# Staging slots, semaphore values, and load order of the adaLN weight units, with a new schedule for the DVE units

A Trainium2 kernel in raw Bass, reviewed for correctness before it was run.

## The reference

~~~python
import jax, jax.numpy as jnp
from jax import lax
import numpy as np
D_MODEL = 2048
BATCH = 1
SEQ = 256
DEPTH = 1
CHUNK = 64
MIX_WIDTH = D_MODEL
RET_HEADS = 4
RET_DIM = MIX_WIDTH // 2 // RET_HEADS
RET_WIDTH = RET_HEADS * RET_DIM
ATT_Q_HEADS = 16
ATT_KV_HEADS = 2
ATT_GROUP = ATT_Q_HEADS // ATT_KV_HEADS
ATT_DIM = (MIX_WIDTH - RET_WIDTH) // ATT_Q_HEADS
ATT_WIDTH = ATT_Q_HEADS * ATT_DIM
ATT_KV_WIDTH = ATT_KV_HEADS * ATT_DIM
WINDOW = 128
WINDOW_CHUNKS = WINDOW // CHUNK
D_FF = 5632
CONV_WIDTH = 3
RET_ROT_BASE = 10000.0
EPS = 1e-6
IN_WIDTH = 4 * RET_WIDTH + ATT_WIDTH + 2 * ATT_KV_WIDTH
N_MOD = 6
kernel_name = "hybrid_retention_swa_convglu_adaln"
def rms_norm(x, g):
    xf = x.astype(jnp.float32)
    y = xf * lax.rsqrt(jnp.mean(xf * xf, axis=-1, keepdims=True) + EPS)
    return (y * g.astype(jnp.float32)).astype(x.dtype)
def modulate(h, shift, scale):
    return h * (1.0 + scale[:, None, :]) + shift[:, None, :]
def rotate_pairs(x, cos, sin):
    x1 = x[..., 0::2]
    x2 = x[..., 1::2]
    c = cos[None, :, None, :].astype(x.dtype)
    s = sin[None, :, None, :].astype(x.dtype)
    return jnp.stack([x1 * c - x2 * s, x1 * s + x2 * c], axis=-1).reshape(x.shape)
def retention(q, k, v, g):
    B, S, _ = q.shape
    NC = S // CHUNK
    q = q.reshape(B, S, RET_HEADS, RET_DIM)
    k = k.reshape(B, S, RET_HEADS, RET_DIM)
    v = v.reshape(B, S, RET_HEADS, RET_DIM)
    pos = jnp.arange(S, dtype=jnp.float32)
    freq = RET_ROT_BASE ** (-jnp.linspace(0.0, 1.0, RET_DIM // 2, dtype=jnp.float32))
    ang = pos[:, None] * freq[None, :]
    cos, sin = jnp.cos(ang), jnp.sin(ang)
    q = rotate_pairs(q, cos, sin)
    k = rotate_pairs(k, cos, sin) * (RET_DIM ** -0.5)
    log_gamma = jnp.log(1.0 - 2.0 ** (-5.0 - jnp.arange(RET_HEADS, dtype=jnp.float32)))
    idx = jnp.arange(CHUNK, dtype=jnp.float32)
    intra_decay = jnp.exp(log_gamma[:, None, None] * jnp.abs(idx[:, None] - idx[None, :]))
    k_decay = jnp.exp(log_gamma[:, None] * (CHUNK - 1 - idx)[None, :])
    q_decay = jnp.exp(log_gamma[:, None] * (idx + 1.0)[None, :])
    chunk_decay = jnp.exp(log_gamma * CHUNK)
    qc = q.reshape(B, NC, CHUNK, RET_HEADS, RET_DIM)
    kc = k.reshape(B, NC, CHUNK, RET_HEADS, RET_DIM)
    vc = v.reshape(B, NC, CHUNK, RET_HEADS, RET_DIM)
    scores = jnp.einsum('bnchd,bnmhd->bnhcm', qc, kc) * intra_decay
    intra = jnp.einsum('bnhcm,bnmhe->bnche', scores, vc)
    def step(state, inp):
        qn, kn, vn = inp
        cross = jnp.einsum('bchd,hc,bhde->bche', qn, q_decay, state)
        kv = jnp.einsum('bchd,hc,bche->bhde', kn, k_decay, vn)
        state = state * chunk_decay[None, :, None, None] + kv
        return state, cross
    state0 = jnp.zeros((B, RET_HEADS, RET_DIM, RET_DIM), jnp.float32)
    xs = (jnp.moveaxis(qc, 1, 0), jnp.moveaxis(kc, 1, 0), jnp.moveaxis(vc, 1, 0))
    _, cross = lax.scan(step, state0, xs)
    o = intra.astype(jnp.float32) + jnp.moveaxis(cross, 0, 1)
    o = o.reshape(B, S, RET_HEADS, RET_DIM)
    o = o * lax.rsqrt(jnp.mean(o * o, axis=-1, keepdims=True) + EPS)
    o = o.reshape(B, S, RET_WIDTH).astype(g.dtype)
    return jax.nn.silu(g) * o
def shift_chunks(t, s):
    if s == 0:
        return t
    return jnp.concatenate([jnp.zeros_like(t[:, :s]), t[:, :-s]], axis=1)
def window_sink_attention(q, k, v, sinks):
    B, S, _ = q.shape
    NC = S // CHUNK
    qc = q.reshape(B, NC, CHUNK, ATT_KV_HEADS, ATT_GROUP, ATT_DIM) * (ATT_DIM ** -0.5)
    kc = k.reshape(B, NC, CHUNK, ATT_KV_HEADS, ATT_DIM)
    vc = v.reshape(B, NC, CHUNK, ATT_KV_HEADS, ATT_DIM)
    shifts = list(range(WINDOW_CHUNKS - 1, -1, -1))
    kw = jnp.concatenate([shift_chunks(kc, s) for s in shifts], axis=2)
    vw = jnp.concatenate([shift_chunks(vc, s) for s in shifts], axis=2)
    key_shift = jnp.repeat(jnp.array(shifts, jnp.int32), CHUNK)
    valid = (jnp.arange(NC, dtype=jnp.int32)[:, None] - key_shift[None, :]) >= 0
    s = jnp.einsum('bncKgd,bnmKd->bnKgcm', qc, kw).astype(jnp.float32)
    s = jnp.where(valid[None, :, None, None, None, :], s, -jnp.inf)
    sink = sinks.astype(jnp.float32).reshape(ATT_KV_HEADS, ATT_GROUP)[None, None, :, :, None, None]
    m = jnp.maximum(jnp.max(s, axis=-1, keepdims=True), sink)
    p = jnp.exp(s - m)
    denom = jnp.sum(p, axis=-1, keepdims=True) + jnp.exp(sink - m)
    p = (p / denom).astype(v.dtype)
    o = jnp.einsum('bnKgcm,bnmKd->bncKgd', p, vw)
    return o.reshape(B, S, ATT_WIDTH)
def conv_glu(h, w_up, w_conv, b_conv, w_down):
    u = h @ w_up
    a, b = jnp.split(u, 2, axis=-1)
    a = lax.conv_general_dilated(
        a, w_conv[:, None, :], window_strides=(1,), padding=[(CONV_WIDTH - 1, 0)],
        dimension_numbers=('NWC', 'WIO', 'NWC'), feature_group_count=D_FF) + b_conv
    return (jax.nn.silu(a) * b) @ w_down
def setup_inputs(seed: int = 0) -> dict:
    key = jax.random.key(seed)
    ks = jax.random.split(key, 20)
    f32 = jnp.float32
    n = lambda k, shape, s: jax.random.normal(k, shape, f32) * s
    return {
        "x": n(ks[0], (BATCH, SEQ, D_MODEL), 1.0),
        "c": n(ks[1], (BATCH, D_MODEL), 1.0),
        "w_ada": n(ks[2], (DEPTH, D_MODEL, N_MOD * D_MODEL), 0.5 * D_MODEL ** -0.5),
        "b_ada": n(ks[3], (DEPTH, N_MOD * D_MODEL), 0.02),
        "g_mix": 1.0 + n(ks[4], (DEPTH, D_MODEL), 0.05),
        "w_in": n(ks[5], (DEPTH, D_MODEL, IN_WIDTH), D_MODEL ** -0.5),
        "b_in": n(ks[6], (DEPTH, IN_WIDTH), 0.02),
        "sinks": n(ks[7], (DEPTH, ATT_Q_HEADS), 1.0),
        "w_out": n(ks[8], (DEPTH, MIX_WIDTH, D_MODEL), MIX_WIDTH ** -0.5),
        "g_ffn": 1.0 + n(ks[9], (DEPTH, D_MODEL), 0.05),
        "w_up": n(ks[10], (DEPTH, D_MODEL, 2 * D_FF), D_MODEL ** -0.5),
        "w_conv": n(ks[11], (DEPTH, CONV_WIDTH, D_FF), CONV_WIDTH ** -0.5),
        "b_conv": n(ks[12], (DEPTH, D_FF), 0.02),
        "w_down": n(ks[13], (DEPTH, D_FF, D_MODEL), D_FF ** -0.5),
        "w_final_ada": n(ks[14], (D_MODEL, 2 * D_MODEL), 0.5 * D_MODEL ** -0.5),
        "b_final_ada": n(ks[15], (2 * D_MODEL,), 0.02),
        "g_final": 1.0 + n(ks[16], (D_MODEL,), 0.05),
    }
def reference(x, c, w_ada, b_ada, g_mix, w_in, b_in, sinks, w_out, g_ffn,
              w_up, w_conv, b_conv, w_down, w_final_ada, b_final_ada, g_final):
    split_at = [RET_WIDTH, 2 * RET_WIDTH, 3 * RET_WIDTH, 4 * RET_WIDTH,
                4 * RET_WIDTH + ATT_WIDTH, 4 * RET_WIDTH + ATT_WIDTH + ATT_KV_WIDTH]
    c_act = jax.nn.silu(c)
    for l in range(DEPTH):
        mod = c_act @ w_ada[l] + b_ada[l]
        sh1, sc1, gt1, sh2, sc2, gt2 = jnp.split(mod, N_MOD, axis=-1)
        h = modulate(rms_norm(x, g_mix[l]), sh1, sc1)
        proj = h @ w_in[l] + b_in[l]
        rq, rk, rv, rg, aq, ak, av = jnp.split(proj, split_at, axis=-1)
        ret = retention(rq, rk, rv, rg).astype(x.dtype)
        att = window_sink_attention(aq, ak, av, sinks[l])
        mix = jnp.concatenate([ret, att], axis=-1) @ w_out[l]
        x = x + gt1[:, None, :] * mix
        h = modulate(rms_norm(x, g_ffn[l]), sh2, sc2)
        x = x + gt2[:, None, :] * conv_glu(h, w_up[l], w_conv[l], b_conv[l], w_down[l])
    fmod = c_act @ w_final_ada + b_final_ada
    f_shift, f_scale = jnp.split(fmod, 2, axis=-1)
    return modulate(rms_norm(x, g_final), f_shift, f_scale)
_drawn_inputs = setup_inputs
def setup_inputs(seed=0):
    import zlib
    import numpy as np
    out = dict(_drawn_inputs(seed))
    spreads = {}
    factors = {'g_mix': 4.289, 'b_in': 6.597, 'sinks': 8.0, 'g_ffn': 3.695, 'b_conv': 8.0}
    for name, (base, spread) in spreads.items():
        noise = np.random.default_rng([zlib.crc32(name.encode()), seed]).standard_normal(out[name].shape)
        drawn = base * np.exp(spread * noise) if base else spread * noise
        out[name] = __import__('jax').numpy.asarray(drawn.astype(out[name].dtype))
    for name, factor in factors.items():
        out[name] = (out[name] * factor).astype(out[name].dtype)
    return out
~~~

## The kernel before

This version passed the check below.

Parts that the change does not touch are left out, as marked.

~~~python
from contextlib import ExitStack
import numpy as np
import concourse.bass as bass
from concourse import mybir
F32 = mybir.dt.float32
F32R = mybir.dt.float32r
ALU = mybir.AluOpType
ACT = mybir.ActivationFunctionType
P = 128
D, S, FF = 2048, 256, 5632
CHUNK = 64
KT = D // P
TT = S // P
RH, RD = 4, 256
AH, AKV, AD = 16, 2, 64
FT = FF // P
EPS = 1e-6
GW = 1024
RING = 4
COL_RQ, COL_RK, COL_RV, COL_RG, COL_AQ, COL_AK = (i * GW for i in range(6))
AKV_W = 2 * AKV * AD
AK_TILES = GW // AKV_W
STAGE_K = ((0, 1), (2, 3), (4, 5, 6, 7), (8, 9, 10, 11), (12, 13, 14, 15))
AQ_STEPS = (0, 2, 6, 8, 12, 15, 18, 21, 24, 27, 30, 33, 38, 39, 40, 41)
AK_STEPS = (36, 37, 42, 43)
SPILL_STEPS = (((1,), (3,), (4,), (5,)), ((7,), (9,), (10,), (11,)),
               ((13, 14), (16, 17), (19, 20), (22, 23)), ((25, 26), (28, 29), (31, 32), (34, 35)),
               ((44, 45), (46, 47), (48, 49), (50, 51)))
SPILL_BANK = ((5, 6) * 4, (5, 6) * 4, (5, 6) * 4, (5, 6) * 4, (5, 6, 3, 4) * 2)
STEP_P0 = 42
STEP_RV, STEP_RG, STEP_WO0, STEP_WO1, STEP_UP = (52 + KT * i for i in range(5))
P_RV, P_RG, P_WO = STEP_RV - STEP_P0, STEP_RG - STEP_P0, STEP_WO0 - STEP_P0
UG = FF // (GW // 4)
STEP_DN = STEP_UP + UG * KT // 2
STEPS = STEP_DN + 2 * FT
LOOP = 8
Y_PARTS = ((0, 0, GW), (0, GW, D), (1, 0, GW), (1, GW, GW + 512), (1, GW + 512, D))
ADA_PAIRS = 4
JOB_SH2, JOB_SC2, JOB_GT1, JOB_GT2, JOB_FSC, JOB_FSH = 4, 6, 8, 10, 12, 14
JOBS = 16
JOB_DVE = JOB_SH2 + 1
PE_SLOTS = (7, 8)
PAIR_AT = (0, 3, 6, 9, 12, 15, 18, 21)
P_SUMS = 24
AQ_BANK, AK_BANK, RV_BANKS, RG_BANKS, RET_BANK = (0, 1, 2, 4), 3, (5, 6, 3, 4), (7, 3, 5, 6), 4
FRONT_SLOTS, DVE_FIRST = 6, 8
ADA_BANK, FIRST_BANKS = (None, 7, 3, 7, 7), (7, 3)
UNIT_STEPS = ((19, 20, 23, 24), (31, 32, 34), (38, 39, 39, 40, 41, 41), range(42, 48), (49, 51, 53, 54), range(55, 66), (66, 66, 67, 67, 68, 69),
              (72, 72, 73, 74, 75, 76, 77, 77, 78, 79, 79, 80, 81, 82, 83), (84, 87, 87, 88), range(91, 98),
              (100, 101, 102, 103, 104, 105, 107, 108, 109), (111, 112, 113, 114, 115))
AHEAD_6 = range(16, 38)
UNITS = [step for group in UNIT_STEPS for step in group]
def build(nc, x, c, w_ada, b_ada, g_mix, w_in, b_in, sinks, w_out, g_ffn, w_up, w_conv, b_conv,
          w_down, w_final_ada, b_final_ada, g_final, rot, decay, masks, eye, out):
    ctx = ExitStack()
    with ctx:
        def sb(name, shape, dt=F32):
            return ctx.enter_context(nc.sbuf_tensor(name, shape, dt))
        def sem(name):
            return ctx.enter_context(nc.semaphore(name))
        raw = sb("raw", [P, RING, 2 * GW])
        whi = sb("whi", [P, RING, GW], F32R)
        wlo = sb("wlo", [P, RING, GW], F32R)
        hh = sb("hh", [P, KT, 2, S], F32R)
        hhi, hlo = hh[:, :, 0, :], hh[:, :, 1, :]
        ada_raw = sb("ada_raw", [P, RING, GW])
        acc = sb("acc", [P, 4, GW])
        xb = sb("xb", [P, TT, D])
        gate = sb("gate", [P, D])
        arena = sb("arena", [P, 12288])
        ident = sb("ident", [P, P])
        ones = sb("ones", [P, P])
        c_act = sb("c_act", [P, KT])
        c_pad = sb("c_pad", [P, KT, 32])
        pick = sb("pick", [P, 2])
        g_col = sb("g_col", [P, 2, KT])
        conv_col = sb("conv_col", [P, 2 * FT])
        conv_col2 = sb("conv_col2", [P, 2 * FT + 10])
        rqk_col = sb("rqk_col", [P, 2, 8])
        mod_col = sb("mod_col", [P, 4, KT])
        sink_b = sb("sink_b", [P, AH])
        ssq = sb("ssq", [P, 16])
        rstd = sb("rstd", [P, 8])
        smx = sb("smx", [P, 6, 16])
        aqT = arena[:, 0:2048].rearrange("p (i s) -> p i s", s=S)
        k2 = arena[:, 2048:2560].rearrange("p (i s) -> p i s", s=S)
        av = [arena[:, c:c + P] for c in (2560, 2560 + P, 10752)]
        cs = arena[:, 2816:3328].rearrange("p (i s) -> p i s", s=S)
        probs = arena[:, 3328:5376].rearrange("p (h k) -> p h k", k=2 * P)
        p0, p1 = probs[:, :, 0:P], probs[:, :, P:2 * P]
        dec = arena[:, 5376:6400].rearrange("p (h k) -> p h k", k=S)
        rows = arena[:, 3328:3328 + 4 * 256].rearrange("p (i n) -> p i n", n=256)
        qT = arena[:, 6400:8448].rearrange("p (h e s) -> p h e s", e=2, s=S)
        kT = arena[:, 8448:10496].rearrange("p (h e s) -> p h e s", e=2, s=S)
        qk_flat = [arena[:, c:c + D].rearrange("p (h n) -> p h n", h=RH) for c in (6400, 8448)]
        sT, o_sb = qk_flat
        qk_part = [a.rearrange("p (h n) -> p h n", h=RH) for a in (xb[:, 0, :], gate[:, :])]
        ada_more = [arena[:, c:c + GW] for c in (0, GW, 4352, 4352 + GW, 10880)]
        xT = arena[:, 6400:10496].rearrange("p (k s) -> p k s", s=S)
        mask = arena[:, 10496:10752]
        pT = probs
        avT = arena[:, 12032:12032 + S]
        mod_tmp = arena[:, 11520:12032].rearrange("p (i s) -> p i s", s=S)
        rot_tmp = xb[:, 0, :].rearrange("p (i h s) -> p i h s", i=2, s=S)
        v_sb = xb[:, 0, :].rearrange("p (t e) -> p t e", t=TT)
        g_sb = gate[:, :].rearrange("p (t e) -> p t e", t=TT)
        xn1 = raw[:, 2:4, :]
        xn = arena[:, 0:4096].rearrange("p (t n) -> p t n", t=TT)
        actT = arena[:, 0:FT * S]
        glu_tmp = arena[:, FT * S:FT * S + 4 * S].rearrange("p (i s) -> p i s", s=S)
        glu_in = gate[:, 0:4 * S].rearrange("p (i s) -> p i s", s=S)
        g_fin = acc[:, 2:4, :].rearrange("p a n -> p (a n)")
        fsc_row = arena[:, 0:D]
        x_gain = arena[:, 0:D].rearrange("p (t n) -> p t n", t=TT)
        res1_tmp, res2_tmp = (a.rearrange("p i s -> p (i s)") for a in (mod_tmp, glu_tmp[:, 0:2, :]))
        ps = ctx.enter_context(nc.psum_tensor("ps", [P, 8, 512], F32))
        x_in = [sem(f"x_in{t}") for t in range(TT)]
        rows_in = sem("rows_in")
        const_in = sem("const_in")
        rot_in = sem("rot_in")
        late_in = sem("late_in")
        cact_in = sem("cact_in")
# ... lines 123 to 133 left out
        acc_zero = sem("acc_zero")
        ada_acc = sem("ada_acc")
        ada_pe = sem("ada_pe")
        ada_rows = sem("ada_rows")
        den_ready = sem("den_ready")
# ... lines 139 to 151 left out
        hhi_ready = sem("hhi_ready")
        hlo_ready = sem("hlo_ready")
        aq_ready = sem("aq_ready")
        k2_ready = sem("k2_ready")
        vt_ps = sem("vt_ps")
        av_ready = sem("av_ready")
        spill_act = sem("spill_act")
        spill_dve = sem("spill_dve")
        spill = sem("spill")
        rot_done = sem("rot_done")
        sc_ps = sem("sc_ps")
        sc_done = sem("sc_done")
        nm_ready = sem("nm_ready")
        exp_done = sem("exp_done")
        esink = sem("esink")
        p_norm = sem("p_norm")
        pt_ps = sem("pt_ps")
        pt_done = sem("pt_done")
        pt_used = sem("pt_used")
        att_ready = sem("att_ready")
        v_ready = sem("v_ready")
        g_raw = sem("g_raw")
        g_ready = sem("g_ready")
        st_ps = sem("st_ps")
        st_ready = sem("st_ready")
        o_ps = sem("o_ps")
        o_ssq = sem("o_ssq")
        o_out = sem("o_out")
        mix_ready = sem("mix_ready")
        mixt_ps = sem("mixt_ps")
        out_ps = sem("out_ps")
        gt_ps = sem("gt_ps")
        gt_ready = sem("gt_ready")
        x1_part = sem("x1_part")
        x1_ssq = sem("x1_ssq")
        var_ready = sem("var_ready")
        root_ready = sem("root_ready")
        rstd_ready = sem("rstd_ready")
        xn2_ready = sem("xn2_ready")
        xn2_ps = sem("xn2_ps")
        glu_part = sem("glu_part")
        glu_sum = sem("glu_sum")
        glu_lin = sem("glu_lin")
        glu_conv = sem("glu_conv")
        glu_silu = sem("glu_silu")
        glu_done = sem("glu_done")
        x2_part = sem("x2_part")
        x2_ssq = sem("x2_ssq")
        fsc_ps = sem("fsc_ps")
        fsc_ready = sem("fsc_ready")
        fin_scale = sem("fin_scale")
        x_scaled = sem("x_scaled")
        fsh_ps = sem("fsh_ps")
        y_ready = sem("y_ready")
        dve_link = sem("dve_link")
        block = ctx.enter_context(nc.Block())
        def raw_slot(step):
            return step // 2 % RING
        def raw_of(step):
            return raw[:, raw_slot(step), step % 2 * GW:(step % 2 + 1) * GW]
        def raw_value(step):
            chunks = [n for n in range(raw_slot(step), step // 2 + 1, RING) if 2 * n >= STEP_RV]
            return sum(32 if STEP_UP <= 2 * n < STEP_DN else 16 for n in chunks)
        def rows_before(job):
            return KT * job - KT * JOB_DVE
        def bias_value(job):
            return 32 * (job + 1) if type(job) is int and job <= JOB_SH2 else 16 * job + 16 * (JOB_DVE + 1)
        PAIRS = KT // 2
        def ada_slot(job, k):
            if job < 2:
                return k % (2 * RING)
            if job < JOB_SH2:
                return 2 + (KT * (job - 2) + k) % FRONT_SLOTS
            if job == JOB_SH2:
                return PE_SLOTS[k % 2]
            n = rows_before(job) + k
            return n % 2 if n < DVE_FIRST else n % RING
        def ada_of_slot(slot):
            return ada_raw[:, slot, :] if slot < RING else ada_more[slot - RING]
        def ada_value(job, k):
            if job < 2:
                return 16 * (2 * job + k // 8 + 1)
            if job < JOB_SH2:
                return 16 * (4 + (KT * (job - 2) + k) // FRONT_SLOTS + 1)
            if job == JOB_SH2:
                return 16 * ((4 + 2 * KT // FRONT_SLOTS) * (1 - k % 2) + k // 2 + 1)
            n = rows_before(job) + k
            if n < DVE_FIRST:
                return 16 * (4 + n // 2 + 1)
            before = 4 + DVE_FIRST // 2 if n % RING < 2 else 4 + 2 * KT // FRONT_SLOTS + 1
            return 16 * (before + (n - DVE_FIRST) // RING + 1)
        def summed(job, part=1):
            return job + 1 + part if job == 0 else job + 2
        def x_bank(b):
            return (0, 1, 2, 4, 5, 6, 0, 1)[b]
        def acc_of(job):
            return job % 4 if job < JOB_GT2 else (job - JOB_GT2) % 4
        def x_gained(n):
            t, b = (n % 4) // 2, n % 2
            cb = slice(GW + b * 512, GW + (b + 1) * 512)
            return x_gain[:, t, b * 512:(b + 1) * 512], xb[:, t, cb], g_fin[:, cb]
        def mod_parts(job, part=1):
            if job == 0:
                return [(1, 2 * part, 2, slice(0, 2)), (0, 2 * part, 2, slice(2, 4))]
            if job < JOB_SH2:
                return [(1, 4 * job, 4, slice(0, 8, 2)), (0, 4 * job, 4, slice(1, 8, 2))]
            if job == JOB_SH2:
                return [(3, 0, 4, slice(0, 8, 2)), (3, 4, 4, slice(1, 8, 2))]
            return [(3 if job < JOB_SC2 else 2, 8 * (job % 2), 8, slice(0, 8))]
        H_ATT, H_RET, H_UP, H_ACT = KT, KT + 4, KT + 8, 2 * KT + 8
        @block.sync
        def _(sp):
            def load(chunk, src, k=2):
                if chunk >= RING:
                    sp.wait_ge(lo_ready, 2 * (chunk - RING + 1))
                sp.dma_start(raw[:, chunk % RING, :].rearrange("p (k n) -> p k n", k=k), src)\
                    .then_inc(raw_in[chunk % RING], 16)
            xin = x[0].rearrange("(t p) n -> p t n", p=P)
            for t in range(TT):
                sp.dma_start(xb[:, t, :], xin[:, t, :]).then_inc(x_in[t], 16)
            sp.dma_start(ident[:, :], eye[:, :]).then_inc(rows_in, 16)
            sp.dma_start(rows[0:KT, 0, 0:P], g_mix[0].rearrange("(k p) -> k p", p=P)).then_inc(rows_in, 16)
            sp.dma_start(rows[KT:2 * KT, 0, 0:P], g_ffn[0].rearrange("(k p) -> k p", p=P)).then_inc(rows_in, 16)
            for j in range(2):
                sp.dma_start(rows[FT * j:FT * (j + 1), 1, 0:P],
                             w_conv[0, j].rearrange("(k p) -> k p", p=P)).then_inc(rows_in, 16)
            sp.dma_start(rows[0:FT, 2, 0:P], w_conv[0, 2].rearrange("(k p) -> k p", p=P)).then_inc(rows_in, 16)
            sp.dma_start(rows[FT:2 * FT, 2, 0:P], b_conv[0].rearrange("(k p) -> k p", p=P)).then_inc(rows_in, 16)
            sp.dma_start(rows[2 * FT:2 * FT + 10, 2, 0:P],
                         b_in[0, COL_AQ:COL_AK + AKV_W].rearrange("(k p) -> k p", p=P)).then_inc(rows_in, 16)
            sp.dma_start(rows[0:8, 3, :], b_in[0, 0:2 * GW].rearrange("(k p) -> k p", p=RD)).then_inc(rows_in, 16)
            w_in_k = w_in[0].rearrange("(k p) n -> p k n", p=P)
            def load_step(step, src, k):
                if step >= 2 * RING:
                    sp.wait_ge(lo_ready, step - 2 * RING + (3 if step in AHEAD_6 else 1))
                sp.dma_start(raw_of(step).rearrange("p (k n) -> p k n", k=k), src)\
                    .then_inc(front_in[step % (2 * RING)], 16)
            def load_queries(k):
                load_step(AQ_STEPS[k], w_in_k[:, k:k + 1, COL_AQ:COL_AQ + GW], 1)
            def load_heads(stage, group):
                col = (COL_RQ, COL_RK)[group // 2] + group % 2 * (GW // 2)
                for n, step in enumerate(SPILL_STEPS[stage][group]):
                    k = STAGE_K[stage][2 * n]
                    load_step(step, w_in_k[:, k:k + 2, col:col + GW // 2], 2)
            def load_keys_values(n):
                load_step(AK_STEPS[n], w_in_k[:, 4 * n:4 * n + 4, COL_AK:COL_AK + AKV_W], AK_TILES)
            def after_unit(job, k):
                sp.wait_ge(ada_in[ada_slot(job, k)], ada_value(job, k))
            after_unit(0, 5)
            load_queries(0)
            after_unit(0, 7)
            load_heads(0, 0)
            load_queries(1)
            load_heads(0, 1)
            sp.wait_ge(xt_ps, 8)
            load_heads(0, 2)
            load_heads(0, 3)
            after_unit(0, 13)
            load_queries(2)
            after_unit(0, 15)
            load_heads(1, 0)
            load_queries(3)
            load_heads(1, 1)
# ... lines 315 to 375 left out
            with sp.Fori(8, 10) as turn:
                down_turn(turn, turn * LOOP - FT, 1, range(4))
            sp.wait_ge(fsc_ps, 4)
            sp.dma_start(g_fin, g_final.rearrange("(a n) -> a n", a=1).broadcast_to([P, D])).then_inc(gfin_in, 16)
            down_turn(10, 10 * LOOP - FT, 1, range(4))
            yout = out[0].rearrange("(t p) n -> p t n", p=P)
            for n, (t, c0, c1) in enumerate(Y_PARTS):
                sp.wait_ge(y_ready, n + 1)
                sp.dma_start(yout[:, t, c0:c1], xb[:, t, c0:c1]).then_inc(stored, 16)
            sp.wait_ge(stored, 16 * len(Y_PARTS))
        @block.gpsimd
        def _(pool):
            ada_k = w_ada[0].rearrange("(p k) n -> p k n", k=KT)
            ada_2k = w_ada[0, :, 0:2 * D].rearrange("(p k) (s n) -> p k s n", k=KT, s=2)
            fin_k = w_final_ada.rearrange("(p k) n -> p k n", k=KT)
            def column(job):
                if job < JOB_SH2:
                    return job * 512
                part = {JOB_SH2: 3 * D, JOB_SC2: 4 * D, JOB_GT1: 2 * D, JOB_GT2: 5 * D, JOB_FSC: D, JOB_FSH: 0}
                return part[job - job % 2] + (job % 2) * GW
            def start_acc(job):
                a, col = acc[:, acc_of(job), :], column(job)
                before = [j for j in range(job) if acc_of(j) == acc_of(job)]
                if before and before[-1] < JOB_GT1:
                    pool.wait_ge(ada_red, summed(before[-1]))
                elif before:
                    pool.wait_ge(gt_ps, 2 * (before[-1] - JOB_GT1 + 1))
                nc.gpsimd.memset(a, 0.0).then_inc(acc_zero, 1)
                pool.wait_ge(acc_zero, job + 1)
                if job == 0:
                    for s in range(2):
                        dst = a[0:1, :].rearrange("a (part s n) -> a part s n", part=2, s=2)[:, :, s, :]
                        src = b_ada[0:1, s * D:s * D + 512].rearrange("a (part n) -> a part n", part=2)
                        pool.dma_start(dst, src).then_inc(bias_in, 16)
                elif job <= JOB_SH2:
                    for j in range(2):
                        first = col + j * (D if job < JOB_SH2 else 512)
                        pool.dma_start(a[32 * j:32 * j + 1, 0:512], b_ada[0:1, first:first + 512]).then_inc(bias_in, 16)
                elif job < JOB_FSC:
                    pool.dma_start(a[0:1, :], b_ada[0:1, col:col + GW]).then_inc(bias_in, 16)
                else:
                    pool.dma_start(a[0:1, :], b_final_ada[col:col + GW].rearrange("(a n) -> a n", a=1)).then_inc(bias_in, 16)
            def load_unit(job, k, slot):
                col, dst = column(job), ada_of_slot(slot).rearrange("p (a n) -> p a n", a=1)
                if job < JOB_SH2:
                    src = ada_2k[:, bass.ds(k, 1), :, col:col + 512]
                    dst = dst.rearrange("p a (s n) -> p a s n", s=2)
                else:
                    src = (ada_k if job < JOB_FSC else fin_k)[:, bass.ds(k, 1), col:col + GW]
                pool.dma_start(dst, src).then_inc(ada_in[slot], 16)
            def first_units(part):
                if part:
                    pool.wait_ge(front_in[0], 16)
                for i in range(2 * RING):
                    if i % 2 == 0 and part:
                        pool.wait_ge(ada_pe, i // 2 + 1)
                    k, first = 4 * (i // 2), i % 2 * D + 256 * part
                    pool.dma_start(ada_of_slot(i).rearrange("p (k n) -> p k n", k=4),
                                   ada_k[:, k:k + 4, first:first + 256]).then_inc(ada_in[i], 16)
            def eight_units(job, turn):
                for i in range(2 * RING):
                    if i % 2 == 0:
                        pool.wait_ge(ada_pe, turn * RING + (PAIRS * job - RING + i // 2 + 1))
                    load_unit(job, turn * 8 + i, i)
            def four_units(job, turn):
                for i in range(RING):
                    pool.wait_ge(ada_acc, turn * RING + (rows_before(job) - RING + i + 1))
                    load_unit(job, turn * RING + i, i)
            def pair_units(job, n):
                if job == JOB_SH2 and n == 0:
                    pool.wait_ge(hlo_ready, KT)
                else:
                    pool.wait_ge(ada_pe, PAIRS * job + n - (0 if job == JOB_SH2 else 2))
                for k in (2 * n, 2 * n + 1):
                    load_unit(job, k, ada_slot(job, k))
            def dve_unit(n):
                job, k = JOB_DVE + n // KT, n % KT
                if n < 2:
                    pool.wait_ge(ada_pe, PAIRS + 5)
                elif n < DVE_FIRST + 2:
                    pool.wait_ge(ada_acc, n - 1)
                elif n < DVE_FIRST + RING:
                    pool.wait_ge(ada_pe, PAIRS * JOB_SH2)
                else:
                    pool.wait_ge(ada_acc, n - RING + 1)
                load_unit(job, k, ada_slot(job, k))
            nc.gpsimd.memset(c_pad[:, :, :], 0.0).then_inc(pad_zero, 1)
            start_acc(0)
            nc.gpsimd.memset(ones[:, :], 1.0).then_inc(ones_ready, 1)
            nc.gpsimd.memset(pick[:, :], 0.0).then_inc(ones_ready, 1)
            pool.wait_ge(ones_ready, 2)
            for j in range(4):
                nc.gpsimd.memset(pick[32 * j:32 * (j + 1), j % 2:j % 2 + 1], 1.0).then_inc(ones_ready, 1)
            pool.wait_ge(ones_ready, 6)
            def next_acc(job):
                pool.wait_ge(bias_in, bias_value(job))
                start_acc(job + 1)
            first_units(0)
            next_acc(0)
            first_units(1)
            next_acc(1)
            eight_units(1, 0)
            next_acc(2)
            eight_units(1, 1)
            next_acc(3)
            for n in range(3):
                pair_units(2, n)
            dve_unit(0)
            dve_unit(1)
            next_acc(4)
            for n in range(3, PAIRS):
                pair_units(2, n)
            dve_unit(2)
            dve_unit(3)
            for n in range(3):
                pair_units(3, n)
            next_acc(5)
            for n in range(3, PAIRS):
                pair_units(3, n)
                if n in (3, 5, 6, 7):
                    dve_unit({3: 4, 5: 5, 6: 6, 7: 7}[n])
            dve_unit(10)
            dve_unit(11)
            dve_unit(8)
            dve_unit(9)
            pair_units(JOB_SH2, 0)
            next_acc(6)
            for n in range(12, 3 * KT):
                for pair in range(1, PAIRS):
                    if UNITS[n - RING] < STEP_P0 + PAIR_AT[pair] <= UNITS[n - RING + 1]:
                        pair_units(JOB_SH2, pair)
                dve_unit(n)
            next_acc(7)
            next_acc(8)
            for job in range(JOB_GT1, JOBS - 1):
                with pool.Fori(0, KT // RING) as turn:
                    four_units(job, turn)
                if job > JOB_GT1:
                    next_acc(job)
            with pool.Fori(0, KT // RING) as turn:
                four_units(JOBS - 1, turn)
            pool.wait_ge(fin_scale, 4)
            for n in (4, 5, 6):
                pool.wait_ge(x2_part, n + 1)
                nc.gpsimd.tensor_tensor(*x_gained(n), ALU.mult).then_inc(x_scaled, 1)
        @block.scalar
        def _(act):
            def hi(step):
                if step < STEP_RV:
                    act.wait_ge(front_in[step % (2 * RING)], 16 * (step // (2 * RING) + 1))
                else:
                    act.wait_ge(raw_in[raw_slot(step)], raw_value(step))
                if step >= RING:
                    act.wait_ge(step_done, step - RING + 1)
                nc.scalar.activation(whi[:, step % RING, :], raw_of(step), ACT.Copy).then_inc(hi_ready, 1)
            def hi_turn(i, step0, steps):
                if i % 2 == 0:
                    act.wait_ge(raw_in[raw_slot(step0 + i)], steps * (4 if step0 < STEP_DN else 2) + raw_value(step0 + i))
                act.wait_ge(step_done, steps + (step0 + i - RING + 1))
                nc.scalar.activation(whi[:, i % RING, :], raw_of(step0 + i),
                                     ACT.Copy).then_inc(hi_ready, 1)
            def hi_group(step0, start=0, stop=KT):
                for step in range(step0 + start, step0 + stop):
                    hi(step)
            def modulate(k, kind, src, tmp_base, h_base):
                if k >= 2:
                    act.wait_ge(hlo_ready, h_base + k - 1)
                nc.scalar.activation(mod_tmp[:, k % 2, :], src, ACT.Identity, scale=mod_col[:, kind, k:k + 1],
                                     bias=mod_col[:, kind + 1, k:k + 1]).then_inc(tmp_ready, 1)
                act.wait_ge(tmp_ready, tmp_base + k + 1)
                nc.scalar.activation(hhi[:, k, :], mod_tmp[:, k % 2, :], ACT.Copy).then_inc(hhi_ready, 1)
            def root(n, width):
                act.wait_ge(var_ready, n)
                nc.scalar.activation(rstd[:, 0:width], rstd[:, 0:width], ACT.Sqrt).then_inc(rstd_ready, 1)
            def token_root(t, part_ready, done):
                act.wait_ge(var_ready, part_ready)
                act.wait_ge(done, 6 + 2 * t)
                nc.scalar.activation(rstd[:, t:t + 1], ssq[:, 13 + 2 * t:14 + 2 * t], ACT.Sqrt,
                                     bias=ssq[:, t:t + 1]).then_inc(root_ready, 1)
            act.dma_start(c_act[:, :], c[0].rearrange("(p k) -> p k", k=KT)).then_inc(cact_in, 16)
            act.wait_ge(cact_in, 16)
            nc.scalar.activation(c_act[:, :], c_act[:, :], ACT.Silu).then_inc(cact_ready, 1)
            act.wait_ge(pad_zero, 1)
            act.wait_ge(cact_ready, 1)
            nc.scalar.activation(c_pad[:, :, 0], c_act[:, :], ACT.Copy).then_inc(cact_ready, 1)
            sink = arena[:, 6400:8448]
            for t in range(TT):
                act.wait_ge(x_in[t], 16)
                if t:
                    act.wait_ge(ssq_ready, t)
                nc.scalar.activation(sink, xb[:, t, :], ACT.Square, accum_out=ssq[:, t:t + 1]).then_inc(ssq_ready, 1)
            root(1, TT)
            act.wait_ge(rstd_ready, 1)
            nc.scalar.activation(xn1[:, 1, :], xb[:, 1, :], ACT.Copy, scale=rstd[:, 1:2]).then_inc(xn_ready, 1)
            for b in range(0, 8, 2):
                act.wait_ge(xt_ps, b + 1)
                nc.scalar.activation(xT[:, 2 * b:2 * b + 2, :].rearrange("p k s -> p (k s)"), ps[:, x_bank(b), :],
                                     ACT.Copy).then_inc(xt_even, 1)
            def first_heads(which, half):
# ... lines 575 to 651 left out
            for p in range(P_WO):
# ... lines 653 to 661 left out
                elif p == 25:
                    act.wait_ge(ada_pe, PAIRS * (JOB_SH2 + 1))
                    act.dma_start(dec, decay[:, :, 0:S]).then_inc(dec_in, 16)
                elif p in (30, 31):
# ... lines 666 to 809 left out
        def _(dve):
# ... lines 811 to 823 left out
            def ada_row(a, w, c_col):
                nc.vector.scalar_tensor_tensor(a, w, c_col, a, ALU.mult, ALU.add).then_inc(ada_acc, 1)
            def ada(job, k):
                if k == 0:
                    dve.wait_ge(bias_in, bias_value(job))
                dve.wait_ge(ada_in[ada_slot(job, k)], ada_value(job, k))
                if rows_before(job) + k:
                    dve.wait_ge(ada_acc, rows_before(job) + k)
                ada_row(acc[:, acc_of(job), :], ada_of_slot(ada_slot(job, k)), c_act[:, k:k + 1])
            def first_rows(part):
                dve.wait_ge(bias_in, bias_value(0))
                dve.wait_ge(ada_pe, RING * (part + 1))
                a = acc[:, 0, 512 * part:512 * (part + 1)]
                nc.vector.tensor_tensor(a, ps[:, FIRST_BANKS[part], :], a, ALU.add).then_inc(ada_rows, 1)
            def pe_rows(job):
                dve.wait_ge(bias_in, bias_value(job))
                dve.wait_ge(ada_pe, PAIRS * (job + 1))
                a = acc[:, acc_of(job), 0:512]
                nc.vector.tensor_tensor(a, ps[:, ADA_BANK[job], :], a, ALU.add).then_inc(ada_rows, 1)
            def ada_turn(job, buf, turn, i):
                if i == 0:
                    dve.wait_ge(bias_in, bias_value(job))
                dve.wait_ge(ada_in[i], job * 64 + turn * 16 + ada_value(JOB_GT2, i) - 64 * JOB_GT2)
                dve.wait_ge(ada_acc, rows_before(job) + turn * RING + i)
                ada_row(acc[:, bass.ds(buf, 1), :], ada_raw[:, i:i + 1, :], c_act[:, bass.ds(turn * RING + i, 1)])
            def mod_cols(job, bank, col0, part=1):
# ... lines 850 to 1020 left out
            for p in range(P_WO):
# ... lines 1022 to 1024 left out
                if p == 28:
                    dve.wait_ge(ada_red, summed(JOB_DVE))
                    mod_cols(JOB_SH2, ADA_BANK[JOB_SH2], 0)
                    mod_cols(JOB_DVE, ADA_BANK[JOB_SH2], 8)
                lo_units(STEP_P0 + p)
                if p == 12:
                    add_heads(4, 3)
                    values_out()
                if p == PAIR_AT[-1] + 4:
                    pe_rows(JOB_SH2)
                if 6 <= p < 10:
                    for i in range(4 * (p - 6), 4 * (p - 5)):
# ... lines 1037 to 1109 left out
            def token_part(t, done):
# ... lines 1111 to 1114 left out
                nc.vector.scalar_tensor_tensor(part, part, EPS, c, ALU.add, ALU.add).then_inc(var_ready, 1)
            def token_rstd(t, before):
                dve.wait_ge(root_ready, before + t + 1)
                nc.vector.reciprocal(rstd[:, t:t + 1], rstd[:, t:t + 1]).then_inc(rstd_ready, 1)
            def x_norm(t, b):
# ... lines 1120 to 1268 left out
        def _(pe):
# ... lines 1270 to 1323 left out
            def sum_columns(job, bank, col0):
                if job <= JOB_SH2:
                    pe.wait_ge(ada_rows, summed(job))
                else:
                    pe.wait_ge(ada_acc, rows_before(job + 1))
                for i in range(4 if job <= JOB_SH2 else 0):
                    last = nc.tensor.matmul(ps[:, bank, col0 + 2 * i:col0 + 2 * i + 2],
                                            acc[:, acc_of(job), i * P:(i + 1) * P], pick[:, :], start=True, stop=True)
                for i in range(0 if job <= JOB_SH2 else 8):
                    last = nc.tensor.matmul(ps[:, bank, col0 + i:col0 + i + 1], acc[:, acc_of(job), i * P:(i + 1) * P],
                                            ones[:, 0:1], start=True, stop=True)
                last.then_inc(ada_red, 1)
            def sum_rows(job, bank0, done):
                pe.wait_ge(ada_acc, rows_before(job + 1))
                for b in range(2):
                    nc.tensor.matmul(ps[:, bank0 + b, :], ones[:, :], acc[:, acc_of(job), b * 512:(b + 1) * 512],
                                     start=True, stop=True).then_inc(done, 1)
            def sum_rows_halves(job, bank, done):
                pe.wait_ge(ada_acc, rows_before(job + 1))
                for b in range(2):
                    last = nc.tensor.matmul(ps[b * (P // 2):(b + 1) * (P // 2), bank, :], ones[:, 0:P // 2],
# ... lines 1345 to 1354 left out
            def first_pair(part, n):
                for u in (2 * n, 2 * n + 1):
# ... lines 1357 to 1359 left out
                    for j in range(4):
                        last = nc.tensor.matmul(ps[32 * j:32 * (j + 1), FIRST_BANKS[part], s * 256:(s + 1) * 256],
                                                c_pad[:, 4 * (u // 2) + j, :],
                                                ada_of_slot(slot)[:, j * 256:(j + 1) * 256],
                                                start=u == 0, stop=True, skip_group_check=True)
                last.then_inc(ada_pe, 1)
            def ada_pair(job, n):
                if n == 0:
                    pe.wait_ge(mod_ready, 5 if job == JOB_SH2 else job)
                bank = ADA_BANK[job]
                for j in range(2):
# ... lines 1371 to 1373 left out
                    for b in range(2):
                        row = 32 * (2 * j + b)
                        last = nc.tensor.matmul(ps[row:row + 32, bank, :], c_pad[:, k, :],
                                                ada_of_slot(slot)[:, b * 512:(b + 1) * 512],
                                                start=n == 0, stop=True, skip_group_check=True)
                last.then_inc(ada_pe, 1)
            pe.wait_ge(cact_ready, 2)
            pe.wait_ge(ones_ready, 6)
# ... lines 1382 to 1543 left out
            for p in range(P_WO):
# ... lines 1545 to 1557 left out
                if p in PAIR_AT:
                    ada_pair(JOB_SH2, PAIR_AT.index(p))
                if 2 <= p < 6:
                    if p == 2:
# ... lines 1562 to 1584 left out
                if p == P_SUMS:
                    sum_columns(JOB_SH2, ADA_BANK[JOB_SH2], 0)
                    sum_columns(JOB_DVE, ADA_BANK[JOB_SH2], 8)
                elif p in (27, 31, 35, 39):
                    ret_scores((p - 27) // 4)
# ... lines 1590 to 1671 left out
_INS = ["x", "c", "w_ada", "b_ada", "g_mix", "w_in", "b_in", "sinks", "w_out", "g_ffn", "w_up", "w_conv", "b_conv",
# ... lines 1673 to 1690 left out
def kernel(**inputs):
# ... lines 1692 to 1696 left out
    for name, a in given.items():
        arrays[f"in_{name}"] = a
        args.append(nc.dram_tensor(f"in_{name}", a.shape, mybir.dt.from_np(a.dtype), kind="ExternalInput").ap())
    args.append(nc.dram_tensor("out_y", (1, S, D), F32, kind="ExternalOutput").ap())
# ... lines 1701 to 1704 left out
~~~

## The change

The change gives all four front modulation jobs one uniform rotation over eight staging slots, in place of a six-slot rotation that left two slots for early DVE units. The DVE jobs then always rotate over slots 0 to 3, so `ada_slot` and `ada_value` reduce to simple arithmetic and `FRONT_SLOTS` and `DVE_FIRST` disappear. The DVE units start at step 38 rather than 19, and `UNIT_STEPS` is respread over the later steps. The pool queue loads the first DVE units after job 3 and interleaves the second-shift job's pairs with the rest.

~~~diff
--- before.py
+++ after.py
@@ -42,13 +42,12 @@
 PE_SLOTS = (7, 8)
 PAIR_AT = (0, 3, 6, 9, 12, 15, 18, 21)
 P_SUMS = 24
 AQ_BANK, AK_BANK, RV_BANKS, RG_BANKS, RET_BANK = (0, 1, 2, 4), 3, (5, 6, 3, 4), (7, 3, 5, 6), 4
-FRONT_SLOTS, DVE_FIRST = 6, 8
 ADA_BANK, FIRST_BANKS = (None, 7, 3, 7, 7), (7, 3)
-UNIT_STEPS = ((19, 20, 23, 24), (31, 32, 34), (38, 39, 39, 40, 41, 41), range(42, 48), (49, 51, 53, 54), range(55, 66), (66, 66, 67, 67, 68, 69),
-              (72, 72, 73, 74, 75, 76, 77, 77, 78, 79, 79, 80, 81, 82, 83), (84, 87, 87, 88), range(91, 98),
-              (100, 101, 102, 103, 104, 105, 107, 108, 109), (111, 112, 113, 114, 115))
+UNIT_STEPS = (range(38, 55), range(55, 66), (66, 66, 67, 67, 68, 69, 70),
+              (72, 72, 73, 74, 75, 76, 77, 77, 78, 79, 79, 80, 81, 82, 83), (84, 85, 86, 87, 87, 88), range(91, 100),
+              range(100, 111), range(111, 115))
 AHEAD_6 = range(16, 38)
 UNITS = [step for group in UNIT_STEPS for step in group]
 def build(nc, x, c, w_ada, b_ada, g_mix, w_in, b_in, sinks, w_out, g_ffn, w_up, w_conv, b_conv,
           w_down, w_final_ada, b_final_ada, g_final, rot, decay, masks, eye, out):
@@ -220,27 +219,24 @@
         def ada_slot(job, k):
             if job < 2:
                 return k % (2 * RING)
             if job < JOB_SH2:
-                return 2 + (KT * (job - 2) + k) % FRONT_SLOTS
+                return k % (2 * RING)
             if job == JOB_SH2:
                 return PE_SLOTS[k % 2]
             n = rows_before(job) + k
-            return n % 2 if n < DVE_FIRST else n % RING
+            return n % RING
         def ada_of_slot(slot):
             return ada_raw[:, slot, :] if slot < RING else ada_more[slot - RING]
         def ada_value(job, k):
             if job < 2:
                 return 16 * (2 * job + k // 8 + 1)
             if job < JOB_SH2:
-                return 16 * (4 + (KT * (job - 2) + k) // FRONT_SLOTS + 1)
+                return 16 * (2 * job + k // (2 * RING) + 1)
             if job == JOB_SH2:
-                return 16 * ((4 + 2 * KT // FRONT_SLOTS) * (1 - k % 2) + k // 2 + 1)
+                return 16 * (2 * JOB_SH2 * (1 - k % 2) + k // 2 + 1)
             n = rows_before(job) + k
-            if n < DVE_FIRST:
-                return 16 * (4 + n // 2 + 1)
-            before = 4 + DVE_FIRST // 2 if n % RING < 2 else 4 + 2 * KT // FRONT_SLOTS + 1
-            return 16 * (before + (n - DVE_FIRST) // RING + 1)
+            return 16 * (2 * JOB_SH2 + n // RING + 1)
         def summed(job, part=1):
             return job + 1 + part if job == 0 else job + 2
         def x_bank(b):
             return (0, 1, 2, 4, 5, 6, 0, 1)[b]
@@ -444,19 +440,15 @@
             def pair_units(job, n):
                 if job == JOB_SH2 and n == 0:
                     pool.wait_ge(hlo_ready, KT)
                 else:
-                    pool.wait_ge(ada_pe, PAIRS * job + n - (0 if job == JOB_SH2 else 2))
+                    pool.wait_ge(ada_pe, PAIRS * job + n - (0 if job == JOB_SH2 else 3))
                 for k in (2 * n, 2 * n + 1):
                     load_unit(job, k, ada_slot(job, k))
             def dve_unit(n):
                 job, k = JOB_DVE + n // KT, n % KT
-                if n < 2:
-                    pool.wait_ge(ada_pe, PAIRS + 5)
-                elif n < DVE_FIRST + 2:
-                    pool.wait_ge(ada_acc, n - 1)
-                elif n < DVE_FIRST + RING:
-                    pool.wait_ge(ada_pe, PAIRS * JOB_SH2)
+                if n < RING:
+                    pool.wait_ge(ada_pe, PAIRS * JOB_SH2 - RING + n // 2 + 1)
                 else:
                     pool.wait_ge(ada_acc, n - RING + 1)
                 load_unit(job, k, ada_slot(job, k))
             nc.gpsimd.memset(c_pad[:, :, :], 0.0).then_inc(pad_zero, 1)
@@ -479,27 +471,21 @@
             eight_units(1, 1)
             next_acc(3)
             for n in range(3):
                 pair_units(2, n)
-            dve_unit(0)
-            dve_unit(1)
             next_acc(4)
             for n in range(3, PAIRS):
                 pair_units(2, n)
-            dve_unit(2)
-            dve_unit(3)
             for n in range(3):
                 pair_units(3, n)
             next_acc(5)
             for n in range(3, PAIRS):
                 pair_units(3, n)
-                if n in (3, 5, 6, 7):
-                    dve_unit({3: 4, 5: 5, 6: 6, 7: 7}[n])
-            dve_unit(10)
-            dve_unit(11)
-            dve_unit(8)
-            dve_unit(9)
+            for n in range(RING):
+                dve_unit(n)
             pair_units(JOB_SH2, 0)
+            for n in range(RING, 12):
+                dve_unit(n)
             next_acc(6)
             for n in range(12, 3 * KT):
                 for pair in range(1, PAIRS):
                     if UNITS[n - RING] < STEP_P0 + PAIR_AT[pair] <= UNITS[n - RING + 1]:
~~~

## The check

The check is the build for the chip, then a run in the instruction-level simulator with its race detector on. The run must end, and the outputs must be finite and agree with the reference within bounds. The ways it can end:

A. it passes
B. a data race: two accesses to the same memory (SBUF, PSUM or DRAM) that nothing orders, a PSUM bank conflict among them
C. a semaphore race: a wait that different increments can meet, or an increment or clear that is not ordered with a wait and can change what the wait sees
D. deadlock or hang: instructions wait on each other for ever, whether the build finds the cycle, the simulator stops, or the run times out
E. NaN or inf turns up in an output or on the way
F. wrong values: finite, but they differ from the reference by more than the check allows
G. a read of memory that was never written or still holds another tile's data, or an access out of bounds
H. the build refuses the kernel: no space, an operand or instruction that the hardware rules do not allow, or a check of the builder such as low-precision accumulation
I. the chip stops the program with an error

## The review, before the run

**Semaphore values per slot.** Jobs 0 to 3 each load every slot 0..7 twice.
- `16 * (2 * job + k // 8 + 1)` gives 16/32, 48/64, 80/96 and 112/128, which is correct.
- Job 4 on slot 7 starts at 16·9 = 144 after eight earlier loads. Slot 8 starts at 16. Both match `2 * JOB_SH2 * (1 - k % 2) + k // 2 + 1`.
- DVE units on slots 0..3 start at 144 and add 16 every four units.
- `ada_turn` uses `ada_value(JOB_GT2, i)` = 16·29, plus 64 per job and 16 per turn. This is consistent.

**Slot reuse.**
- `pair_units` for jobs 2 and 3 waits for `PAIRS * job + n - 3`. The slot's previous pair is four pairs back, so this is exact.
- `dve_unit(0..3)` waits for `ada_pe` 29, 29, 30, 30. Job 3's last uses of slots 0..3 are its pairs 4 and 5, which finish at 29 and 30. Safe.
- Later units wait for `ada_acc >= n - RING + 1`. Exact.
- Job 4, n = 0 waits for `hlo_ready` 16. That covers slot 8's overlap with `mod_tmp` and, through the modulation chain, job 3's last use of slot 7.
- Slots 4 and 5 lie in `aqT`, which needs all of `hh` before it can be complete. Slot 7 lies in `dec`, whose load waits for `ada_pe` 40. No new race is visible.

**Accumulators and bias.** `next_acc(4)`, `(5)` and `(6)` wait for sums of jobs 1, 2 and 3, whose loads all precede them in the pool queue. Safe.

**Unit count.** 17+11+7+15+6+9+11+4 = 80, which is five jobs of 16. No DVE unit is lost from `UNITS`.

**Early order.** DVE unit 4 (step 42) is now behind the `hlo_ready` wait of job 4's first pair. Before the change unit 12, at step 41, was behind the same wait, so this is no tighter.

**Job 4 pairs 1 to 7: the place that deserves the least trust.** These are issued only inside `for n in range(12, 3 * KT)`, when `UNITS[n - RING] < STEP_P0 + PAIR_AT[pair] <= UNITS[n - RING + 1]`. The pair steps are 45, 48, 51, 54, 57, 60 and 63.

In the old schedule `UNITS[8]` and `UNITS[9]` were both 39 and step 45 was index 16, so pair 1 came at n = 19. Now `UNITS[i]` is 38 + i for i up to 27:
- Pair 1 (45) needs `UNITS[n - 3]` = 45, so n - 3 = 7 and n = 10. The loop starts at 12, where the test is 46 < 45, which is false. It stays false for every later n.
- Units 4..11 are issued by the plain `for n in range(RING, 12): dve_unit(n)`, which has no pair test. **Pair 1 is never loaded.**
- Pair 2 (48) matches at n = 13: 47 < 48 <= 48.

The consequence follows in order:
- PE reaches p = 3 and calls `ada_pair(JOB_SH2, 1)`. Its k = 2 and 3 need slot 7 at 16·10 = 160 and slot 8 at 32. Only pair 0 was loaded, so they hold 144 and 16. The wait lines are elided, but `ada_value` exists for them.
- `ada_pe` stays at 32 + 1 = 33.
- Pool at n = 13 calls `pair_units(JOB_SH2, 2)`, which waits for `ada_pe >= 8*4 + 2 = 34`.
- PE waits for a DMA that no instruction issues, and pool waits for PE. DVE cannot go past unit 12, because unit 13 is queued behind the pool's wait. SP and ACT then run out of released weight slots.

Nothing else increments `ada_in[7]` or `ada_in[8]` in this span, so nothing frees the cycle. This is the unsatisfiable set of waits that the Trainium skill's "Debugging Trainium Hangs" page lists first. Everything before it looks ordered, so no race or bad value should be reported earlier.

**Shapes, dtypes, PSUM and numerics.** Matmul shapes, banks and start flags are unchanged. Safe.

Chances: A 2%, B 2%, C 1%, D 93%, E 0.3%, F 0.7%, G 0.5%, H 0.3%, I 0.2%.

Forecast: D

## The result

The version deadlocked.

~~~text
DeadlockException: Deadlock detected!
simulate(): machine quiescent with 49 timeline(s) still parked — deadlock:
  core 0 I-1496: parked on SemWait { wait: SyncWait { sync_type: semaphore, id: 135, ant_name: Some("step_done"), wait_mode: sem_ge_imm, wait_value: Some(47), wait_reg: None }, receive_overhead_ns: 8 }
  core 0 I-1498: parked on DeviceAcquire { device: Engine { engine: Activation, component: WAIT_STAGE }, role: OTHER, parts: DeviceParts { mask: 65535, mode: 0 } }
  core 0 I-179: parked on SemWait { wait: SyncWait { sync_type: semaphore, id: 134, ant_name: Some("lo_ready"), wait_mode: sem_ge_imm, wait_value: Some(52), wait_reg: None }, receive_overhead_ns: 0 }
  core 0 I-2824: parked on SemWait { wait: SyncWait { sync_type: semaphore, id: 164, ant_name: Some("sc_ps"), wait_mode: sem_ge_imm, wait_value: Some(16), wait_reg: None }, receive_overhead_ns: 7 }
  core 0 I-2826: parked on DeviceAcquire { device: Engine { engine: DVE, component: WAIT_STAGE }, role: OTHER, parts: DeviceParts { mask: 65535, mode: 0 } }
  core 0 I-2828: parked on DeviceAcquire { device: Engine { engine: DVE, component: WAIT_STAGE }, role: OTHER, parts: DeviceParts { mask: 65535, mode: 0 } }
  core 0 I-2830: parked on DeviceAcquire { device: Engine { engine: DVE, component: WAIT_STAGE }, role: OTHER, parts: DeviceParts { mask: 65535, mode: 0 } }
  core 0 I-2832: parked on DeviceAcquire { device: Engine { engine: DVE, component: WAIT_STAGE }, role: OTHER, parts: DeviceParts { mask: 65535, mode: 0 } }
  core 0 I-6144: parked on DeviceAcquire { device: Engine { engine: PE, component: WAIT_STAGE }, role: OTHER, parts: DeviceParts { mask: 65535, mode: 0 } }
  core 0 I-6144: parked on SemWait { wait: SyncWait { sync_type: semaphore, id: 130, ant_name: Some("ada_in7"), wait_mode: sem_ge_imm, wait_value: Some(160), wait_reg: None }, receive_overhead_ns: 29 }
  core 0 I-6145: parked on DeviceAcquire { device: Engine { engine: PE, component: WAIT_STAGE }, role: OTHER, parts: DeviceParts { mask: 65535, mode: 0 } }
  core 0 I-6147: parked on DeviceAcquire { device: Engine { engine: PE, component: WAIT_STAGE }, role: OTHER, parts: DeviceParts { mask: 65535, mode: 0 } }
  core 0 I-6148: parked on DeviceAcquire { device: Engine { engine: PE, component: WAIT_STAGE }, role: OTHER, parts: DeviceParts { mask: 65535, mode: 0 } }
  core 0 I-6150: parked on DeviceAcquire { device: Engine { engine: PE, component: WAIT_STAGE }, role: OTHER, parts: DeviceParts { mask: 65535, mode: 0 } }
[cut]
~~~

## The repair

A later version passed the same check. Against the failing version:

~~~diff
--- before.py
+++ after.py
@@ -477,22 +477,20 @@
                 pair_units(2, n)
             for n in range(3):
                 pair_units(3, n)
             next_acc(5)
             for n in range(3, PAIRS):
                 pair_units(3, n)
             for n in range(RING):
                 dve_unit(n)
             pair_units(JOB_SH2, 0)
-            for n in range(RING, 12):
-                dve_unit(n)
             next_acc(6)
-            for n in range(12, 3 * KT):
+            for n in range(RING, 3 * KT):
                 for pair in range(1, PAIRS):
                     if UNITS[n - RING] < STEP_P0 + PAIR_AT[pair] <= UNITS[n - RING + 1]:
                         pair_units(JOB_SH2, pair)
                 dve_unit(n)
             next_acc(7)
             next_acc(8)
             for job in range(JOB_GT1, JOBS - 1):
                 with pool.Fori(0, KT // RING) as turn:
                     four_units(job, turn)
~~~

## Why

The fault joins a changed line to an unchanged one. The new table starts `UNIT_STEPS = (range(38, 55), range(55, 66), ...`, so `UNITS[i]` is 38 + i for i from 0 to 27. The only place that issues pairs 1 to 7 of `JOB_SH2` is still inside `for n in range(12, 3 * KT):`. Its test is `UNITS[n - RING] < STEP_P0 + PAIR_AT[pair] <= UNITS[n - RING + 1]`.

Pair 1 belongs to step 42 + 3 = 45. With `RING` = 4 the test holds only when `UNITS[n - 4]` is 44 and `UNITS[n - 3]` is 45, that is at n = 10. The first trip, n = 12, compares 46 < 45 and fails, as does every later trip. Units 4 to 11, which include n = 10, come from `for n in range(RING, 12):`, which has no pair test. No instruction therefore loads pair 1. In the old table step 45 had index 16, so pair 1 came at n = 19, inside the loop.

Code order on the two queues:
- Pool: `pair_units(JOB_SH2, 0)`, units 4 to 11, `next_acc(6)`, unit 12, then at n = 13 pair 2 (47 < 48 <= 48).
- PE: `ada_pair(JOB_SH2, 0)` at p = 0, then `ada_pair(JOB_SH2, 1)` at p = 3.

PE's pair 1 starts with k = 2 in slot 7. `ada_value` gives 16 * (2 * 4 + 1 + 1) = 160. Slot 7 has had eight loads from jobs 0 to 3 and one from pair 0, which is 144. This is the printed wait: `ada_in7`, `wait_value: Some(160)`.

Pool's pair 2 waits for `ada_pe` at `PAIRS * job + n` = 34. PE can give only 33, which is 32 from jobs 0 to 3 and one from pair 0. Pair 2's load would itself raise slot 7 to 160, so without this reuse wait PE would have taken pair 2's weights for pair 1's. PE waits for a load in slot 7, and the only loads left for that slot stand behind pool's wait on PE.

The other printed waits fit a stalled PE:
- `step_done` at 47 matches `hi(50)`, by 50 - 4 + 1.
- `lo_ready` at 52 matches chunk 29, by 2 * (29 - 4 + 1).
- `sc_ps` at 16 is a semaphore that, by its name, counts score matmuls. The lines that raise it are left out.

The repair removes the separate loop and writes `for n in range(RING, 3 * KT):`. The pair test now runs ahead of every unit from 4 to 47. Pairs 1 to 7 fall at n = 10, 13, 16, 19, 22, 25 and 28, each exactly once. At n = 10 pool waits for `ada_pe` 33, which PE's pair 0 supplies. This cures the fault, because the missing load is now issued; no check is relaxed.

Merging the loops also moves `next_acc(6)` ahead of units 4 to 11. That does not supply pair 1. Keeping the order and adding the same pair test to the loop over 4 to 11 should also work (not run).

The new forms of `ada_slot`, `ada_value`, `pair_units` and `dve_unit`, and the removal of `FRONT_SLOTS` and `DVE_FIRST`, have nothing to do with the fault. The repair leaves them alone, and the repaired version passed.

The dump is cut, so pool's wait on `ada_pe` is not printed; it follows from the code. The exact instruction at which DVE, ACT and SP stopped is also not settled where lines are left out.

## On a chip

Yes, it would hang on a chip too. By the code, PE waits for a DMA that is never issued while pool waits for PE, and the Trainium skill's "Debugging Trainium Hangs" page lists an unsatisfiable set of semaphore waits as a cause of hangs at kernel level. No run on a chip is shown.

## The review in hindsight

The review was right in both letter and cause. The deciding step was to put real numbers into the pair test: "Pair 1 (45) needs `UNITS[n - 3]` = 45, so n - 3 = 7 and n = 10. The loop starts at 12". It then computed slot 7's required value as 160 against 144 held, and the tool printed exactly that wait.

One side remark holds as a bound but does not name where DVE stopped: "DVE cannot go past unit 12, because unit 13 is queued behind the pool's wait." The dump shows a wait on `sc_ps` at 16, DVE's by the instruction ids queued next to it, and by its name a semaphore that PE raises. DVE is held there, not by the missing unit 13. That bound was true but not the one that stopped DVE, and the forecast did not depend on it.

## What to carry to other kernels

When loads are issued by a test that looks for a step between two neighbouring entries of a schedule table, recompute every firing trip after the table changes and check that it lies inside the loop's range. Count that each item is issued exactly once. A loop start that was harmless with the old table can skip an item with the new one, and a peeled loop without the test hides the gap. Then compare the consumer's semaphore value with the sum of the loads that are really issued.
